# A change to a kernel

A Trainium2 kernel in Tile. Each change is traced through the code before it is run; then its result is given, and at the end why.

## The inputs

From the reference program:

~~~python
D_MODEL = 1024
BATCH = 1
SEQ = 512
DEPTH = 1
DEC_BATCH = 8
DEC_SEQ = 1
PAST_LEN = 1024
PAGE_SIZE = 128
SSM_W = D_MODEL // 2
SSM_GROUP = 16
SSM_GROUPS = SSM_W // SSM_GROUP
SSM_STATE = 64
HEAD_DIM = 64
N_HEADS = (D_MODEL - SSM_W) // HEAD_DIM
KV_HEADS = 2
Q_PER_KV = N_HEADS // KV_HEADS
NSA_W = N_HEADS * HEAD_DIM
MIX_W = SSM_W + NSA_W
KV_W = KV_HEADS * HEAD_DIM
CMP_BLOCK = 32
CMP_STRIDE = 16
CMP_HID = 2 * HEAD_DIM
SLC_BLOCK = 64
TOP_N = 16
N_LOCAL_BLOCKS = 2
WINDOW = 512
Q_BLOCK = 128
ROPE_THETA = 500000.0
ROPE_DIM = HEAD_DIM // 4
RMS_EPS = 1e-6
NEG_INF = -1e30
IN_W = 2 * SSM_W + 2 * NSA_W + 6 * KV_W + 3 * N_HEADS
IN_SPLITS = (SSM_W, 2 * SSM_W, 2 * SSM_W + NSA_W, 2 * SSM_W + 2 * NSA_W, 2 * SSM_W + 2 * NSA_W + 6 * KV_W)
kernel_name = 'hymba_s5_nsa_decode_step'
~~~

The reference program's inputs, by name, type and shape:

~~~text
x_prompt: float32 [1, 512, 1024]
x_sample: float32 [8, 1, 1024]
cache_kv: float32 [1, 80, 128, 4, 2, 64]
cache_win: float32 [1, 8, 512, 2, 2, 64]
state_ssm_re: float32 [1, 8, 32, 64]
state_ssm_im: float32 [1, 8, 32, 64]
page_table: int32 [8, 8]
norm_w: float32 [1, 1024]
w_in: float32 [1, 1024, 2840]
gate_b: float32 [1, 8, 3]
q_norm_w: float32 [1, 64]
k_norm_w: float32 [1, 3, 64]
cmp_pe: float32 [1, 2, 32, 64]
cmp_w1: float32 [1, 2, 2048, 128]
cmp_b1: float32 [1, 2, 128]
cmp_w2: float32 [1, 2, 128, 64]
ssm_lam_re: float32 [1, 32, 64]
ssm_lam_im: float32 [1, 32, 64]
ssm_log_step: float32 [1, 32]
ssm_b_re: float32 [1, 32, 64, 16]
ssm_b_im: float32 [1, 32, 64, 16]
ssm_c_re: float32 [1, 32, 16, 64]
ssm_c_im: float32 [1, 32, 16, 64]
ssm_d: float32 [1, 512]
w_glu: float32 [1, 512, 1024]
w_out: float32 [1, 1024, 1024]
~~~

## The kernel

This version passes the check below. Parts that the changes do not touch are left out, as marked.

~~~python
import math
from contextlib import ExitStack
import concourse.bass as bass
import concourse.tile as tile
from concourse import mybir
from concourse._compat import with_exitstack
F32 = mybir.dt.float32
F32R = mybir.dt.float32r
BF16 = mybir.dt.bfloat16
I32 = mybir.dt.int32
AF = mybir.ActivationFunctionType
ALU = mybir.AluOpType
AX = mybir.AxisListType
AFTER = mybir.DependencyInfo(mybir.DependencyClass.Sync, mybir.DependencyReason.DATA)
PSUM = bass.MemoryType.PSUM
DRAM = bass.MemoryType.DRAM
NEG = -1e30
EPS = 1e-6
NH, NP, NLD, NWH, NK, NK3, NS = 16, 5, 4, 8, 8, 2, 4
NWARM, NFILL = 9, 3
HW = 1040
KW = 576
C_ID, C_GRP, C_CAUS, C_CMASK, C_ROPE = 0, 128, 192, 320, 448
C_OK, C_OHB, C_ROPS, C_BLK, C_BASE, C_OHH, C_OHBT, C_DM, C_SEL = 512, 513, 545, 561, 577, 578, 586, 842, 858
NC_CST = 874
def dap(ap, off, dims):
    return bass.AP(tensor=ap.tensor, offset=ap.offset + off, ap=[list(d) for d in dims])
# ... lines 28 to 36 left out
):
    nc = tc.nc
    G, T = nc.gpsimd, nc.tensor
    class PsumFirst:
        def __init__(self, eng):
            self.eng = eng
        def __getattr__(self, name):
            f = getattr(self.eng, name)
            def call(*args, **kw):
                if any(getattr(a, "space", None) == PSUM for a in [*args[1:], *kw.values()]):
                    with tc.high_priority():
                        return f(*args, **kw)
                return f(*args, **kw)
            return call
    V, S = PsumFirst(nc.vector), PsumFirst(nc.scalar)
    big = ctx.enter_context(tc.tile_pool(name="big", bufs=1))
    sm = ctx.enter_context(tc.tile_pool(name="sm", bufs=1))
    dram = ctx.enter_context(tc.tile_pool(name="dram", bufs=1, space=DRAM))
    psum = ctx.enter_context(tc.tile_pool(name="psum", bufs=1, space=PSUM))
    cnt = [0]
    last = {}
    def nm(p):
        cnt[0] += 1
        return f"{p}{cnt[0]}"
    def ht(name, cols=1024, dt=F32, parts=128):
        return big.tile([parts, cols], dt, tag="H", name=nm(name), bufs=NH)
    def pt_(name, cols=1024, dt=F32, parts=128):
        return big.tile([parts, cols], dt, tag="P", name=nm(name), bufs=NP)
    def ld(name, cols=1024, dt=F32, parts=128):
        return big.tile([parts, cols], dt, tag="ld", name=nm(name), bufs=NLD)
    def wh(name, cols=1024):
        return big.tile([128, cols], F32R, tag="wh", name=nm(name), bufs=NWH)
    def st(shape, name, dt=F32, bufs=1, tag=None):
        n = nm(name)
        return sm.tile(shape, dt, tag=tag or n, name=n, bufs=bufs)
    def k2(name, cols=512, parts=128, dt=F32):
        return sm.tile([parts, cols], dt, tag="k2", name=nm(name), bufs=NK)
    def k3(name, cols=512, parts=128, dt=F32):
        return sm.tile([parts, cols], dt, tag="k3", name=nm(name), bufs=NK3)
    def k1(name, cols=128, parts=128, dt=F32):
        return sm.tile([parts, cols], dt, tag="k1", name=nm(name), bufs=NS)
    ROUTE = dict(a="a", tr="t", ac="c", ph="ph", qk="a", S="a", po="a", glu="a", wo="a", pc="a", pcv="a", pcT="t", pT="t", p2="c",
                 mixed="c", cmp="c", gpk="t", gx="t", gs="c", win="c", fin="c")
    BANKS = dict(a=3, t=2, c=2, ph=1)
    def pb(use):
        tag = ROUTE[use]
        return psum.tile([128, 512], F32, tag=tag, name=nm(tag), bufs=BANKS[tag])
    def split(hi, lo, src):
        S.copy(hi, src)
        last["split"] = V.tensor_tensor(lo, src, hi.bitcast(F32), op=ALU.subtract)
    def mm3(out, ah, al, bh, bl, start, stop):
        T.matmul(out, ah, bh, start=start, stop=False, skip_group_check=True)
        T.matmul(out, al, bh, start=False, stop=False, skip_group_check=True)
        T.matmul(out, ah, bl, start=False, stop=stop, skip_group_check=True)
    def run(*gens):
        for g in gens:
            for _ in g:
                pass
    def merge(*streams):
        done = [0] * len(streams)
        live = set(range(len(streams)))
        while live:
            i = min(live, key=lambda j: (done[j] + 0.5) / streams[j][1])
            done[i] += 1
            if next(streams[i][0], 0) == 0:
                live.discard(i)
    def chain(*gens):
        for g in gens:
            yield from g
    xts = [ht("x") for _ in range(4)]
    cst = st([128, NC_CST], "cst")
    nwr = k1("nwr", 128, 8)
    xs_in = pt_("xs", parts=8)
    sp = k1("sp", 128, 34)
    nc.gpsimd.dma_start(sp[0:16], lam_re.rearrange("o (a b) n -> (o a) (b n)", b=2))
# ... lines 112 to 114 left out
    nc.gpsimd.dma_start(ls, log_step.rearrange("o (a b) -> (o a) b", b=2))
    load_x = lambda i: nc.sync.dma_start(xts[i], x_prompt[0, 128 * i:128 * i + 128, :])
    nc.scalar.dma_start(nwr, norm_w.rearrange("o (a n) -> (o a) n", a=8))
    load_x(0)
# ... lines 119 to 124 left out
    def rstd_of(out, ssq, n, parts, cols):
        V.tensor_scalar(out, ssq, 1.0 / n, EPS, op0=ALU.mult, op1=ALU.add)
        return G.tensor_tensor(out, out, mhalf[:parts, :cols], op=ALU.pow)
    wz = k2("wz", 512, dt=BF16)
    V.memset(wz, 0.0)
    pw_ = pb("ph")
    def warm(n):
        for _ in range(n):
            T.matmul(pw_, wz[:, 0:128], wz, start=True, stop=True)
# ... lines 134 to 139 left out
    hTl = [ht("hTl", 1040, F32R) for _ in range(4)]
    h3 = lambda t: t.rearrange("p (k n) -> p k n", n=520)
    def hh(k):
        return hTh[k // 2][:, 520 * (k % 2):520 * (k % 2) + 520]
    def hl(k):
        return hTl[k // 2][:, 520 * (k % 2):520 * (k % 2) + 520]
# ... lines 146 to 148 left out
    S.copy(nwT, p[:, 0:8])
    xsq = [pt_("xsq"), pt_("xsq")]
    def square(eng, ss, xtile, parts):
        if eng is V:
            return V.scalar_tensor_tensor(xsq[1][:parts], xtile, 1.0, xtile, op0=ALU.mult, op1=ALU.mult, accum_out=ss)
        return S.activation(xsq[0][:parts], xtile, AF.Square, accum_out=ss)
    def x_transposes(j, banks, i):
        for k in range(8):
            o = 256 * (k // 4) + 128 * i
            last["xt"] = T.transpose(banks[k % 4][:, o:o + 128], xts[2 * j + i][:, 128 * k:128 * k + 128], ident)
    x_banks = lambda: [pb("ac"), pb("tr"), pb("ac"), pb("tr")]
    def x_split(j, banks, k):
        sl = slice(256 * j, 256 * j + 256)
        p = banks[k % 4][:, 256 * (k // 4):256 * (k // 4) + 256]
        h = S.mul(hh(k)[:, sl], p, nwT[:, k:k + 1])
        return h, V.scalar_tensor_tensor(hl(k)[:, sl], p, nwT[:, k:k + 1], hh(k)[:, sl].bitcast(F32), op0=ALU.mult, op1=ALU.subtract)
    rsd = st([128, 4], "rsd")
    rsT = st([128, 512], "rsT", tag="rsT")
    w_in2 = w_in[0]
    def prep(c0, n=256, cols=None, use=None):
        return list(prep_steps(c0, n, cols, use))[-1]
    def prep_load(c0, n=256, cols=None):
        v = lambda t: t.rearrange("p (k n) -> p k n", n=n)
        parts = []
        for k0, nk in (((0, 4), (4, 4)) if n == 256 else ((0, 3), (3, 3), (6, 2))):
            raw = ld("w", nk * n)
            src = w_in2[128 * k0:128 * (k0 + nk)].rearrange("(k p) n -> p k n", p=128)
            for o, c, m in cols or ((0, c0, n),):
                last["load"] = nc.sync.dma_start(v(raw)[:, :, o:o + m], src[:, :, c:c + m])
            parts.append((raw, k0, nk))
        return parts
    def prep_steps(c0, n=256, cols=None, use=None):
        v = lambda t: t.rearrange("p (k n) -> p k n", n=n)
        tiles = []
        parts = prep_load(c0, n, cols)
        yield
        for raw, k0, nk in parts:
            if use:
                use(v(raw), k0, nk)
            hi, lo = wh("whi", nk * n), wh("wlo", nk * n)
            split(hi, lo, raw)
            tiles += [(v(hi)[:, k], v(lo)[:, k]) for k in range(nk)]
        yield tiles
# ... lines 192 to 194 left out
    def w_split(k, n):
        raw, hi, lo = w0[k // 4]
        sl = slice(256 * (k % 4), 256 * (k % 4) + 256 * n)
        h = S.copy(hi[:, sl], raw[:, sl])
        return h, V.tensor_tensor(lo[:, sl], raw[:, sl], hi[:, sl].bitcast(F32), op=ALU.subtract)
# ... lines 200 to 216 left out
    def in_turn(*steps):
        for f in steps:
            with ExitStack() as s_:
                for i_ in tail:
                    s_.enter_context(tc.issue_after(i_.ins))
                new = f()
            tail[:] = list(new) if len(new) > 1 else tail if not new else [i_ for i_ in tail if i_.ins.engine != new[0].ins.engine] + list(new)
    pr = [None]
    def row_table(i):
        if i == 0:
            pr[0] = pb("ph")
        rb = k1("rb")
        c_ = V.tensor_copy(rb, rsd[:, i:i + 1].to_broadcast([128, 128]))
        T.transpose(pr[0][:, 128 * i:128 * i + 128], rb, ident)
        if i % 2:
            S.copy(rsT[:, 128 * i - 128:128 * i + 128], pr[0][:, 128 * i - 128:128 * i + 128])
        return (c_,)
    xsT = st([128, 64], "xsT", tag="xsT")
    def sample_scale():
        i_ = V.tensor_scalar(xs_in, xs_in, rs, None, op0=ALU.mult)
        p = pb("ph")
        for k in range(8):
            T.transpose(p[:, 8 * k:8 * k + 8], xs_in[:, 128 * k:128 * k + 128], ident[:8, :8])
        V.tensor_tensor(xsT.rearrange("p (k n) -> p k n", n=8), p[:, 0:64].rearrange("p (k n) -> p k n", n=8),
                        nwT.unsqueeze(2).to_broadcast([128, 8, 8]), op=ALU.mult)
        return (i_,)
    def sample_split():
        for kp in range(4):
            dst = h3(hTh[kp])[:, :, 512:520]
            p3 = xsT[:, 16 * kp:16 * kp + 16].rearrange("p (k n) -> p k n", n=8)
            S.copy(dst, p3)
            i_ = V.tensor_tensor(h3(hTl[kp])[:, :, 512:520], p3, dst.bitcast(F32), op=ALU.subtract)
        return (i_,)
# ... lines 250 to 257 left out
    def row_rstd():
        for i in (2, 3):
            last["pow"] = rstd_of(rsd[:, i:i + 1], ssd[i], 1024, 128, 1)
        return ()
# ... lines 262 to 268 left out
    def chan_mm(W, evac_b, evac_a, first=False):
        A = pb("a")
# ... lines 271 to 285 left out
        for c2 in range(2):
            csl = slice(128 * c2, 128 * c2 + 128)
            B = pb("a")
# ... lines 289 to 295 left out
    scr_u = dram.tile([512, 528], F32, name="scr_u")
    scr_y = dram.tile([512, 520], F32, name="scr_y")
    scr_k = dram.tile([4, 240, 128], F32, name="scr_k")
    with tc.issue_after(last["pow"].ins):
        nc.gpsimd.dma_start(scr_k[:, 128:240, :].rearrange("q p n -> p q n"), zt.rearrange("p (q n) -> p q n", q=4))
    U = []
# ... lines 302 to 304 left out
        def evac_b(c2, B):
            V.tensor_tensor(body(ts[c2])[:, 32:64, :], B[:, 0:256].rearrange("p (k s) -> p k s", s=8),
                            rsT[:, 256:512].rearrange("p (k s) -> p k s", s=8), op=ALU.mult)
            V.tensor_copy(ts[c2][:, 0:8], B[:, 256:264])
            V.tensor_copy(ts[c2][:, 520:528], B[:, 256:264])
        def evac_a(A):
            for c2 in range(2):
                V.tensor_tensor(body(ts[c2])[:, 0:32, :], A[:, c2].rearrange("p (k s) -> p k s", s=8),
                                rsT[:, 0:256].rearrange("p (k s) -> p k s", s=8), op=ALU.mult)
# ... lines 314 to 332 left out
    identb = st([128, 128], "identb", BF16)
    with tc.issue_after(last["x"].ins):
        V.tensor_copy(identb, ident)
    identr = st([128, 128], "identr", F32R)
    with tc.issue_after(last["x"].ins):
        V.tensor_copy(identr, ident)
    causb = st([128, 128], "causb", BF16)
    with tc.issue_after(last["x"].ins):
        V.tensor_copy(causb, cst[:, C_CAUS:C_CAUS + 128])
    cmaskb = st([128, 4, 32], "cmaskb", BF16)
    with tc.issue_after(last["x"].ins):
        V.tensor_copy(cmaskb.rearrange("p a b -> p (a b)"), cst[:, C_CMASK:C_CMASK + 128])
    kvt = [big.tile([128, 768], F32, tag="kv", name=f"kvt{i}", bufs=5) for i in range(4)]
    kvs = big.tile([8, 768], F32, tag="kv", name="kvs", bufs=5)
# ... lines 347 to 349 left out
    def rowset(i):
        if i < 4:
            return 128, kvt[i], qraw[i // 2][:, 512 * (i % 2):512 * (i % 2) + 512]
        return 8, kvs, qsr
    QKV = ((1024, 256), (1280, 256), (2048, 256), (2304, 256), (2560, 280))
    def put(i, c, src, copy):
        n, kv_, qk_ = rowset(i)
        if c < 2:
            copy(qk_[:, 256 * c:256 * c + 256], src[:, 0:256])
            return
        kd = c - 2
        copy(kv_[:, 256 * kd:256 * kd + 256], src[:, 0:256])
        if c == 4:
            if i < 4:
                V.scalar_tensor_tensor(gates[:, i, :], src[:, 256:280], rsd[:, i:i + 1], gb, op0=ALU.mult, op1=ALU.add)
            else:
                V.tensor_tensor(gates[:n, i, :], src[:, 256:280], gb[:n], op=ALU.add)
    def qkv_prep(c):
        n = QKV[c][1]
        pz = pb("ph")
        def use(raw, k0, nk):
            for k in range(k0, k0 + nk):
                q = k % 4
                T.matmul(pz[32 * q:32 * q + 8, :n], xsT[:, 8 * k:8 * k + 8], raw[:, k - k0], start=(k < 4), stop=(k >= 4),
                         skip_group_check=True, tile_position=(0, 32 * q))
        W = prep(*QKV[c], use=use)
# ... lines 376 to 381 left out
    def qkv_mm(c, W):
        n = QKV[c][1]
        for i in range(4):
            tsl = slice(128 * i, 128 * i + 128)
            if i % 2 == 0 or n > 256:
                acc = pb("a")
            o = 256 * (i % 2) if n == 256 else 0
            for k in range(8):
                mm3(acc[:, o:o + n], hh(k)[:, tsl], hl(k)[:, tsl], W[k][0], W[k][1], k == 0 and o == 0, k == 7)
            put(i, c, acc[:, o:o + n], lambda out, src: S.mul(out, src, rsd[:, i:i + 1]))
# ... lines 392 to 405 left out
    def part_of(n, w):
        j = 0 if so[0] + n * w <= HW else 1
        o = so[j]
        so[j] += n * w
        return ssm[j][:, o:o + n * w].rearrange("p (a b) -> p a b", b=w)
# ... lines 411 to 414 left out
    MAGIC = 12582912.0
# ... lines 416 to 420 left out
        V.tensor_scalar(n, n, MAGIC, None, op0=ALU.subtract)
# ... lines 422 to 424 left out
        V.tensor_scalar(n, n, 127.0, 8388608.0, op0=ALU.add, op1=ALU.mult)
# ... lines 426 to 429 left out
        V.scalar_tensor_tensor(out, out, 1.0, pw2.bitcast(F32), op0=ALU.add, op1=ALU.mult)
    exp_exact(dt_, spT[:, 34:50], t1, t2)
    V.tensor_tensor(nr, lr, dt_, op=ALU.mult)
    V.tensor_tensor(ang, li, dt_, op=ALU.mult)
    exp_exact(mag, nr, t1, t2)
    V.tensor_scalar(t2, ang, 1.0 / (2 * pi), MAGIC, op0=ALU.mult, op1=ALU.add)
    V.tensor_scalar(t2, t2, MAGIC, None, op0=ALU.subtract)
# ... lines 437 to 441 left out
    PIF = 3.1415925
    V.tensor_scalar(ur, t1, 1536.0, None, op0=ALU.add)
    V.tensor_scalar(ur, ur, 1536.0, None, op0=ALU.subtract)
    V.tensor_tensor(ui, t1, ur, op=ALU.subtract)
# ... lines 446 to 448 left out
    S.activation(cs, t2, AF.Sin, bias=hpi, scale=-1.0)
# ... lines 450 to 453 left out
    NE = 33
    UW = [st([128, 16, NE], "UW", bufs=2, tag="Ssl") for _ in range(2)]
# ... lines 456 to 458 left out
    V.tensor_tensor(gk(th_), ur.unsqueeze(2).to_broadcast([128, 16, NE]), kb, op=ALU.mult)
    V.tensor_scalar(tn, th_, 1.0 / (2 * pi), MAGIC, op0=ALU.mult, op1=ALU.add)
    V.tensor_scalar(tn, tn, MAGIC, None, op0=ALU.subtract)
# ... lines 462 to 464 left out
    V.tensor_tensor(gk(tn), ui.unsqueeze(2).to_broadcast([128, 16, NE]), kb, op=ALU.mult)
    V.tensor_tensor(th_, th_, tn, op=ALU.add)
# ... lines 467 to 470 left out
    V.tensor_tensor(ar, mag, cs, op=ALU.mult)
    V.tensor_tensor(ai, mag, sn, op=ALU.mult)
    V.tensor_tensor(den, lr, lr, op=ALU.mult)
    V.tensor_tensor(t1, li, li, op=ALU.mult)
    V.tensor_tensor(den, den, t1, op=ALU.add)
    V.reciprocal(den, den)
    V.tensor_scalar(nr, ar, 1.0, None, op0=ALU.subtract)
    V.tensor_tensor(t1, nr, lr, op=ALU.mult)
    V.tensor_tensor(t2, ai, li, op=ALU.mult)
    V.tensor_tensor(t1, t1, t2, op=ALU.add)
    V.tensor_tensor(fr, t1, den, op=ALU.mult)
    V.tensor_tensor(t1, ai, lr, op=ALU.mult)
    V.tensor_tensor(t2, nr, li, op=ALU.mult)
    V.tensor_tensor(t1, t1, t2, op=ALU.subtract)
    V.tensor_tensor(fi, t1, den, op=ALU.mult)
    def cmul(eng, orr, oi, xr, xi, yr, yi, s1, s2):
        eng.tensor_tensor(s1, xr, yr, op=ALU.mult)
        eng.tensor_tensor(s2, xi, yi, op=ALU.mult)
        eng.tensor_tensor(orr, s1, s2, op=ALU.subtract)
        eng.tensor_tensor(s1, xr, yi, op=ALU.mult)
        eng.tensor_tensor(s2, xi, yr, op=ALU.mult)
        eng.tensor_tensor(oi, s1, s2, op=ALU.add)
# ... lines 493 to 503 left out
    V.tensor_tensor(mag8, mag, mag, op=ALU.mult)
    V.tensor_tensor(mag8, mag8, mag8, op=ALU.mult)
    V.tensor_tensor(mag8, mag8, mag8, op=ALU.mult)
# ... lines 507 to 525 left out
    h0 = h09[:, :, 0:8, :]
# ... lines 527 to 545 left out
    def ssm_tables(sq):
        gs = slice(4 * sq, 4 * sq + 4)
        P_ = pt_("P")
        Pr, Pi, pt1, pt2 = P_[:, 0:512], P_[:, 512:1024], k2("pt"), k2("pt")
        def v4(t):
            return t.rearrange("p (g s c) -> p g s c", s=8, c=16)
        def pw4(t, e0):
            return t[:, e0:e0 + 8, gs].rearrange("p e g -> p g e").unsqueeze(3).to_broadcast([128, 4, 8, 16])
        def c4(t):
            return t[:, gs].unsqueeze(2).to_broadcast([128, 4, 8, 16])
        V.tensor_tensor(v4(pt1), pw4(pwr, 1), c4(bbr), op=ALU.mult)
        V.tensor_tensor(v4(pt2), pw4(pni, 1), c4(bbi), op=ALU.mult)
        V.tensor_tensor(Pr, pt1, pt2, op=ALU.add)
        V.tensor_tensor(v4(pt1), pw4(pwr, 1), c4(bbi), op=ALU.mult)
        V.tensor_tensor(v4(pt2), pw4(pwi, 1), c4(bbr), op=ALU.mult)
        V.tensor_tensor(Pi, pt1, pt2, op=ALU.add)
# ... lines 562 to 565 left out
        WX = pt_("WX")
# ... lines 567 to 587 left out
        WY = pt_("WY")
        w1_, w2_ = k2("wt"), k2("wt")
        V.tensor_tensor(v4(w1_), pw4(pwr, 0), c4(CTr), op=ALU.mult)
        V.tensor_tensor(v4(w2_), pw4(pni, 0), c4(CTi), op=ALU.mult)
        V.tensor_tensor(WY[:, 0:512], w1_, w2_, op=ALU.add)
        V.tensor_tensor(v4(w1_), pw4(pni, 0), c4(CTr), op=ALU.mult)
        V.tensor_tensor(v4(w2_), pw4(pwr, 0), c4(CNi), op=ALU.mult)
        V.tensor_tensor(WY[:, 512:1024], w1_, w2_, op=ALU.add)
        E = k2("E").rearrange("p (a g k) -> p a g k", a=2, k=64)
# ... lines 597 to 604 left out
    def ssm_run(sq, tabs):
        gs = slice(4 * sq, 4 * sq + 4)
        WX, WY, E = tabs
        S.copy(coef.rearrange("p (g k) -> p g k", k=64)[:, :, 1:64], mag8[:, gs].unsqueeze(2).to_broadcast([128, 4, 63]))
        X = k2("Xc", 576).rearrange("p (a g n) -> p a g n", a=2, n=72)
# ... lines 610 to 621 left out
        A, B, C = p4(ga[:, 0:512]), p4(ga[:, 512:1024]), p4(gc)
# ... lines 623 to 627 left out
        TT = pt_("TT")
# ... lines 629 to 632 left out
        V.tensor_tensor(A, B, ebc(0), op=ALU.mult)
        V.tensor_tensor(C, B, ebc(1), op=ALU.mult)
        HB = k2("HB", 584).rearrange("p (a g n) -> p a g n", a=2, n=73)
# ... lines 636 to 641 left out
        py = [pb("tr"), pb("tr")]
# ... lines 643 to 673 left out
        for part in range(2):
# ... lines 675 to 680 left out
        for part, dp, dsm in ((0, sre_p, sre_s), (1, sim_p, sim_s)):
# ... lines 682 to 684 left out
        n, kv_, q_ = rowset(i)
# ... lines 686 to 699 left out
        V.tensor_tensor(hd, hd, nw_, op=ALU.mult)
# ... lines 701 to 712 left out
        V.tensor_tensor(x1, r_[0], r_[1], op=ALU.subtract)
# ... lines 714 to 724 left out
    sg = [[ht("sg"), ht("sg")] for _ in range(2)]
    sgv = lambda j, ct: sg[j][ct // 2][:, 512 * (ct % 2):512 * (ct % 2) + 512]
    sgS = [st([128, 4, 8], "sgS") for _ in range(2)]
    def gate_prep(i):
        j, wc = i // 2, i % 2
        if j == 0:
            return prep(512 + 256 * wc)
        return prep(0, 256, [(128 * r2 + 64 * g, 1536 + 64 * (4 * g + 2 * wc + r2), 64) for r2 in range(2) for g in range(2)])
    def gate_mm(i, W):
        j, wc = i // 2, i % 2
        def evac_b(c2, B):
            V.tensor_tensor(sgv(j, 2 * wc + c2)[:, 256:512], B[:, 0:256], rsT[:, 256:512], op=ALU.mult)
            S.copy(sgS[j][:, 2 * wc + c2], B[:, 256:264])
        def evac_a(A):
            V.tensor_tensor(sg[j][wc].rearrange("p (c n) -> p c n", c=2)[:, :, 0:256], A,
                            rsT[:, 0:256].unsqueeze(1).to_broadcast([128, 2, 256]), op=ALU.mult)
        yield from chan_mm(W, evac_b, evac_a)
    def silu2(z, th):
        S.activation(th, z, AF.Tanh, scale=0.5)
        V.scalar_tensor_tensor(z, th, 1.0, z, op0=ALU.add, op1=ALU.mult)
    def silu_gates(j):
        for ct in range(4):
            silu2(sgv(j, ct), k3("th"))
            yield 1
    def ssm_all():
        tab = ssm_tables(0)
        yield 1
        for sq in range(4):
            nxt = ssm_tables(sq + 1) if sq < 3 else None
            yield 1
            ssm_run(sq, tab)
            tab = nxt
            yield 1
        ssm_states()
    def dense():
# ... lines 760 to 768 left out
        W0 = qp(0)
        with tc.issue_after(last["load"].ins):
            for b in range(8):
                nc.sync.dma_start(pti[:, b:b + 1], dap(page_table, 8 * b, [[1, 8], [0, 16], [1, 1]]))
# ... lines 773 to 786 left out
        qkv_mm(1, W1)
        Wg.append(gate_prep(1))
        norm_rope(4, False)
        yield 1
        run(gate_mm(0, Wg[0]))
        Wg.append(gate_prep(2))
        norm_rope(0, False)
        norm_rope(1, False)
        yield 1
        run(gate_mm(1, Wg[1]))
        Wg.append(gate_prep(3))
        norm_rope(2, False)
        norm_rope(3, False)
        yield 1
        run(gate_mm(2, Wg[2]))
# ... lines 802 to 804 left out
    merge((dense(), 10), (ssm_all(), 12))
    QB = st([128, 4, 2, 32], "QB", tag="CNi")
    V.memset(QB, 0.0)
    KN = st([128, 2, 8], "KN")
    p = pb("tr")
    qsv = k3("qsv", 512, 8).rearrange("p (r g d) -> p r g d", r=4, g=2)
    V.tensor_copy(qsv, qsr.rearrange("p (g r d) -> p r g d", g=2, d=64))
    for r in range(4):
        T.transpose(p[:, 8 * r:8 * r + 8], qsv[:, r].rearrange("p g d -> p (g d)"), ident[:8, :8])
    for kd in range(2):
        T.transpose(p[:, 32 + 8 * kd:40 + 8 * kd], kvs[:, 256 * (kd + 1):256 * (kd + 1) + 128], ident[:8, :8])
    qv = p[:, 0:32].rearrange("p (r a b) -> p a b r", r=4, b=2)
    for g in range(2):
        for b2 in range(2):
            V.tensor_copy(QB[64 * g:64 * g + 64, :, b2, 4 * g:4 * g + 4], qv[64 * g:64 * g + 64, :, b2, :])
    V.tensor_copy(KN.rearrange("p k b -> p (k b)"), p[:, 32:48])
    QT = [[ht("QT", 1024, F32R) for _ in range(2)] for _ in range(2)]
    KT = [[ht("KT", 1024, F32R) for _ in range(2)] for _ in range(2)]
    QTv = lambda g, r: QT[g][r // 2][:, 512 * (r % 2):512 * (r % 2) + 512]
    KTv = lambda g, a: KT[g][a].rearrange("p (k n) -> p k n", k=2)
    def qk_tile(i):
        _, kv_, q_ = rowset(i)
        qs = pt_("qs", 1024, F32R).rearrange("p (h a d) -> p h a d", a=2, d=64)
        qh = q_.rearrange("p (h d) -> p h d", d=64)
        S.copy(qs[:, :, 0, :], qh)
        V.tensor_tensor(qs[:, :, 1, :], qh, qs[:, :, 0, :].bitcast(F32), op=ALU.subtract)
        ks = pt_("ks", 1024, F32R).rearrange("p (k g a e d) -> p k g a e d", k=2, g=2, a=2, d=64)
        for kd in range(2):
            kz = kv_[:, 256 * kd + 256:256 * kd + 384].rearrange("p (g d) -> p g d", g=2).unsqueeze(2).to_broadcast([128, 2, 2, 64])
            S.copy(ks[:, kd, :, 0], kz)
            V.tensor_tensor(ks[:, kd, :, 1], kz, ks[:, kd, :, 0].bitcast(F32), op=ALU.subtract)
        for g in range(2):
            p = pb("qk")
            for r in range(4):
                T.transpose(p[:, 128 * r:128 * r + 128].bitcast(F32R), qs[:, 4 * g + r].rearrange("p a d -> p (a d)"), identr)
            for hf in range(2):
                S.copy(QT[g][hf].rearrange("p (h n) -> p h n", n=512)[:, :, 128 * i:128 * i + 128],
                       p[:, 256 * hf:256 * hf + 256].rearrange("p (h n) -> p h n", n=128))
            p = pb("qk")
            for kd in range(2):
                for a in range(2):
                    T.transpose(p[:, 256 * a + 128 * kd:256 * a + 128 * kd + 128].bitcast(F32R),
                                ks[:, kd, g, a].rearrange("p e d -> p (e d)"), identr)
            for a in range(2):
                S.copy(KTv(g, a)[:, :, 128 * i:128 * i + 128],
                              p[:, 256 * a:256 * a + 256].rearrange("p (k n) -> p k n", n=128))
            yield 1
    yTh, yTl, wg = [], [], []
    mixS = st([128, 8, 8], "mixS", tag="xsT")
    def load_y():
        for q in range(4):
            raw = k2("yT", 520)
            nc.sync.dma_start(raw, scr_y[128 * q:128 * q + 128])
            if q % 2 == 0:
                yTh.append(ht("yTh", 1040, F32R))
                yTl.append(ht("yTl", 1040, F32R))
            sl = slice(520 * (q % 2), 520 * (q % 2) + 520)
            split(yTh[q // 2][:, sl], yTl[q // 2][:, sl], raw)
    def glu_prep(ct):
        raw, hi, lo = pt_("wg"), ht("wgh", 1024, F32R), ht("wgl", 1024, F32R)
        rv = raw.rearrange("p (k a n) -> p k a n", a=2, n=128)
        for a in range(2):
            nc.sync.dma_start(rv[:, :, a, :], w_glu[0, :, 512 * a + 128 * ct:512 * a + 128 * ct + 128]
                              .rearrange("(k p) n -> p k n", p=128))
        split(hi, lo, raw)
        return hi, lo
    def glu(ct, hi, lo):
        y = lambda t, k, a, n: t[k // 2][:, 520 * (k % 2) + a:520 * (k % 2) + a + n]
        nat = sgv(0, ct).rearrange("p (k t) -> p t k", t=8)
        for n, t0 in ((264, 0), (256, 4)):
            A = [None, None]
            bank = pb("glu")
            for a in (1, 0):
                if n == 264 and a == 0:
                    bank = pb("glu")
                A[a] = bank[:, 256 * a:256 * a + 256] if n == 256 else bank[:, 0:264]
                for k in range(4):
                    wsl = slice(256 * k + 128 * a, 256 * k + 128 * a + 128)
                    o = 66 * t0
                    mm3(A[a], hi[:, wsl], lo[:, wsl], y(yTh, k, o, n), y(yTl, k, o, n), k == 0 and (n == 264 or a == 1), k == 3)
                yield 1
            th = k2("th", 264)
# ... lines 887 to 893 left out
    def load_w1(tile_):
        r = [[tile_("W1r") for _ in range(2)] for _ in range(2)]
        for kd in range(2):
            for a in range(2):
                nc.sync.dma_start(r[kd][a].rearrange("p (j h) -> p j h", h=128),
                                  cmp_w1[0, kd, 1024 * a:1024 * a + 1024].rearrange("(j r) h -> r j h", r=128))
        return r
# ... lines 901 to 905 left out
    GC = math.sqrt(2.0 / math.pi)
    def gelu2(out, pin, n, bias):
        xb, x2 = k3("gx"), k3("gx2")
        for kd in range(2):
            S.activation(xb[:, n * kd:n * kd + n], pin(kd), AF.Identity, bias=bias[:, kd:kd + 1])
        xx, yy = xb[:, :2 * n], x2[:, :2 * n]
        S.activation(yy, xx, AF.Square)
        V.tensor_scalar(yy, yy, 0.044715, 1.0, op0=ALU.mult, op1=ALU.add)
        V.tensor_tensor(yy, yy, xx, op=ALU.mult)
        S.activation(yy, yy, AF.Tanh, scale=GC)
        V.scalar_tensor_tensor(out, yy, 1.0, xx, op0=ALU.add, op1=ALU.mult)
    kcT = st([128, 2, 2, 32], "kcT", F32R)
    vbd = st([128, 2, 4, 64], "vbd", tag="Dm")
    W1h = [[None] * 2 for _ in range(2)]
    W1l = [[None] * 2 for _ in range(2)]
    def compress_prompt():
# ... lines 922 to 931 left out
        for kd in range(2):
            V.tensor_copy(XPv[kd][:, :, 64:66], peT[:, 16 * kd:16 * kd + 16].rearrange("p (a j) -> p j a", j=8))
        ch = pt_("ch")
        for kg in range(4):
            nc.sync.dma_start(ch[32 * kg:32 * kg + 32].rearrange("p (j d) -> p j d", d=64),
                              kvp_rows[:, 64 * kg:64 * kg + 64].rearrange("(c j) d -> c j d", j=16))
        for hf in range(2):
# ... lines 939 to 941 left out
            for kd in range(2):
                V.tensor_copy(XPv[kd][:, 4 * hf:4 * hf + 4, 0:64],
                              p.rearrange("p (j k n) -> p j k n", k=2, n=64)[:, :, kd, :])
        ph = pb("cmp")
        for kd in range(2):
            for jp in range(8):
                for a in range(2):
                    for c in range(2):
                        o = 128 * jp + 64 * c
                        T.matmul(ph[64 * c:64 * c + 64, 65 * kd:65 * kd + 65], W1r[kd][a][:, o:o + 64], XPv[kd][:, jp, a:a + 65],
                                 start=(kd == 0 and jp == 0 and a == 0), stop=(jp == 7 and a == 1), skip_group_check=True,
                                 tile_position=(0, 64 * c))
            yield 1
        V.tensor_tensor(hb, ph[:, 64:130:65], b1T, op=ALU.add)
        hidp = k1("hidp")
        gelu2(hidp, lambda kd: ph[:, 65 * kd:65 * kd + 64], 64, hb)
        V.memset(vbd, 0.0)
        pk = pb("cmp")
        for e in range(2):
            T.matmul(pk[64 * e:64 * e + 64, 0:64], w2[:, 0, :], hidp[:, 0:64], start=True, stop=True, tile_position=(0, 64 * e))
        kcs = k1("kcs", 64)
        S.mul(kcs, pk[:, 0:64], 0.5)
        V.tensor_copy(kcT[:, :, 0, :], kcs.rearrange("p (g c) -> p g c", g=2))
        V.tensor_tensor(kcT[:, :, 1, :], kcs.rearrange("p (g c) -> p g c", g=2), kcT[:, :, 0, :].bitcast(F32), op=ALU.subtract)
        pk = pb("cmp")
        for r in range(4):
            for g in range(2):
                T.matmul(pk[32 * r:32 * r + 32, 64 * g:64 * g + 64], hidp[:, 64 + 32 * g:64 + 32 * g + 32], w2[:, 1, :],
                         start=(g == 0), stop=(g == 1), skip_group_check=True, tile_position=(0, 32 * r))
        for r in range(4):
            sl = slice(32 * r, 32 * r + 32)
            S.mul(vbd[sl, :, r, :], pk[sl, 0:128].rearrange("p (g d) -> p g d", g=2), 0.5)
        yield 1
    sg4 = [t.rearrange("p (r n) -> p r n", n=512) for t in sg[1]]
    after_qk, after_pv = [], []
    def attention(i):
        n = 128 * (i + 1)
        qsl = slice(128 * i, 128 * i + 128)
        den_ = st([128, 3, 8], "den", bufs=2, tag="den")
        cf = st([128, 8, 3], "cf", bufs=2, tag="cf")
        onorm = k2("onorm")
        pc = pb("pc")
        pc4 = pc.rearrange("p (h a c) -> p h a c", a=2, c=32)
        for h in range(8):
            T.matmul(pc4[:, h], QTv(h // 4, h % 4)[:, qsl], kcT[:, h // 4], start=(h == 0), stop=False, skip_group_check=True)
        T.matmul(pc4[:, :, 0], identb, cmaskb[:, i:i + 1, :].to_broadcast([128, 8, 32]), start=False, stop=True,
                 skip_group_check=True)
        pcs = k2("pcs", 256).rearrange("p (h c) -> p h c", c=32)
        V.tensor_reduce(pcs, pc.rearrange("p (h a c) -> p h c a", a=2, c=32), axis=AX.X, op=ALU.add)
        mxc = st([128, 8], "mxc", bufs=2, tag="mxc")
        V.tensor_reduce(mxc, pcs, axis=AX.X, op=ALU.max)
        V.tensor_tensor(pcs, pcs, mxc.unsqueeze(2).to_broadcast([128, 8, 32]), op=ALU.subtract)
        S.activation(pcs, pcs, AF.Exp)
        V.tensor_reduce(den_[:, 0, :], pcs, axis=AX.X, op=ALU.add)
        pcT = k2("pcT", 256)
        def gated(g, oT):
            hs_ = slice(4 * g, 4 * g + 4)
            cg = cf[:, hs_, :]
            V.reciprocal(den_[:, :, hs_], den_[:, :, hs_])
            V.tensor_tensor(cg, gates[:, i, :].rearrange("p (h k) -> p h k", k=3)[:, hs_], den_.rearrange("p k h -> p h k")[:, hs_],
                            op=ALU.mult)
            if i == 0:
                V.tensor_scalar(cg[:, :, 0:1], cg[:, :, 0:1], cst[:, C_OK:C_OK + 1], None, op0=ALU.mult)
            p2 = pb("p2")
            for r in range(4):
                T.transpose(p2[:, 128 * r:128 * r + 128], oT[:, 128 * r:128 * r + 128], ident)
            pcv = pb("pcv")
            T.matmul(pcv[:, 0:256], pcT[:, 128 * g:128 * g + 128], vbd[:, g].rearrange("p r d -> p (r d)"), start=True, stop=True)
            tt = k2("tt").rearrange("p (r b d) -> p r b d", b=2, d=64)
            V.tensor_tensor(tt, p2.rearrange("p (r b d) -> p r b d", b=2, d=64),
                            cg[:, :, 1:3].unsqueeze(3).to_broadcast([128, 4, 2, 64]), op=ALU.mult)
            ov = onorm.rearrange("p (r g d) -> p r g d", g=2, d=64)[:, :, g, :]
            V.tensor_tensor(ov, pcv[:, 0:256].rearrange("p (r d) -> p r d", d=64),
                            cg[:, :, 0:1].to_broadcast([128, 4, 64]), op=ALU.mult)
            G.tensor_tensor(ov, ov, tt[:, :, 0, :], op=ALU.add)
            G.tensor_tensor(ov, ov, tt[:, :, 1, :], op=ALU.add)
            if g == 1:
                after_pv.append(mixed)
        def mixed():
            p = pb("mixed")
            for r in range(4):
                T.transpose(p[:, 128 * r:128 * r + 128], onorm[:, 128 * r:128 * r + 128], ident)
            for hf in range(2):
                o = sg4[hf][:, :, qsl]
                V.scalar_tensor_tensor(o, p[:, 256 * hf:256 * hf + 256].rearrange("p (r n) -> p r n", n=128), 0.5, o,
                                       op0=ALU.mult, op1=ALU.mult)
        for g in range(2):
            P = []
            for r in range(4):
                mx = st([128, 2], "mx", bufs=4, tag="mx")
                pS = []
                for brs in ([slice(0, 2)] if n <= 256 else [slice(0, 1), slice(1, 2)]):
                    m = brs.stop - brs.start
                    bank = pb("S").rearrange("p (b n) -> p b n", b=m)[:, :, :n]
                    for a in range(2):
                        T.matmul(bank, QTv(g, r)[:, qsl], KTv(g, a)[:, brs, :n], start=(a == 0), stop=False, skip_group_check=True)
                    T.matmul(bank[:, :, n - 128:n], identb, causb.unsqueeze(1).to_broadcast([128, m, 128]), start=False, stop=True,
                             skip_group_check=True)
                    pS += [bank[:, b] for b in range(m)]
                    V.tensor_reduce(mx[:, brs], bank, axis=AX.X, op=ALU.max, negate=True)
                prv = pt_("P").rearrange("p (b n) -> p b n", b=2)
                for br in range(2):
                    S.activation(prv[:, br, :n], pS[br], AF.Exp, bias=mx[:, br:br + 1],
                                 accum_out=den_[:, 1 + br, 4 * g + r:4 * g + r + 1])
                P.append(prv)
                yield 1
            if i == 3:
                if g == 0:
                    load_y()
                else:
                    wg.append(glu_prep(0))
            if g == 0:
                p = pb("pcT")
                for g_ in range(2):
                    T.transpose(p[:, 128 * g_:128 * g_ + 128], pcs[:, 4 * g_:4 * g_ + 4].rearrange("p r c -> p (r c)"), ident)
                S.copy(pcT, p[:, 0:256])
            if after_qk:
                after_qk.pop()()
                yield 1
            po = pb("po")
            behind = []
            for kt in range(i + 2):
                if kt <= i:
                    pTs = []
                    for br in range(2):
                        p = pb("pT")
                        for r in range(4):
                            T.transpose(p[:, 128 * r:128 * r + 128], P[r][:, br, 128 * kt:128 * kt + 128], ident)
                        pT = k2("pT")
                        pTs.append((pT, S.copy(pT, p)))
                    behind.append(pTs)
                if kt:
                    with tc.high_priority():
                        for br in range(2):
                            c0 = 256 * (1 + br) + 128 + 64 * g
                            mm = T.matmul(po[64 * br:64 * br + 64, :], kvt[kt - 1][:, c0:c0 + 64], behind[kt - 1][br][0],
                                          start=(kt == 1), stop=(kt == i + 1), tile_position=(0, 64 * br))
                            if br == 0:
                                tc.add_manual_dep(mm.ins, behind[kt - 1][1][1].ins.name, AFTER, reason="pair of column tiles")
# ... lines 1081 to 1084 left out
            while after_pv:
                after_pv.pop()()
            after_qk.append(lambda g=g, oT=oT: gated(g, oT))
    snew = st([64, 8], "snew")
    gr3 = st([64, 4, 3], "gr3")
    idx = st([128, 8, 4], "idx", I32)
    ckv = cache_kv[0].rearrange("f (a j) k g d -> (f a) (j k g d)", j=2)
    XT = {}
    def sample_setup():
        pn = pb("cmp")
        for pr_ in range(4):
            for b2 in range(2):
                T.matmul(pn[32 * b2:32 * b2 + 32, 2 * pr_:2 * pr_ + 2], QB[:, pr_, b2, :], KN[:, :, 2 * pr_ + b2], start=True,
                         stop=True, skip_group_check=True, tile_position=(0, 32 * b2))
        V.tensor_copy(snew, pn[0:64, 0:8])
        pg = pb("cmp")
        for pr_ in range(4):
            T.matmul(pg[0:64, 24 * pr_:24 * pr_ + 24], cst[:8, C_OHBT + 64 * pr_:C_OHBT + 64 * pr_ + 64], gates[:8, 4, :],
                     start=True, stop=True, skip_group_check=True)
        grow = k1("grow", 96, 64).rearrange("p (a k h) -> p a k h", k=3, h=8)
        V.tensor_tensor(grow, pg[0:64, 0:96].rearrange("p (a h k) -> p a k h", h=8, k=3),
                        cst[:64, C_OHH:C_OHH + 8].unsqueeze(1).unsqueeze(1).to_broadcast([64, 4, 3, 8]), op=ALU.mult)
        V.tensor_reduce(gr3, grow, axis=AX.X, op=ALU.add)
        with tc.issue_after(last["nr"].ins):
            for jq in range(4):
                V.tensor_scalar(idx[:, :, jq], pti, 64.0, cst[:, C_BASE:C_BASE + 1], op0=ALU.mult, op1=ALU.add)
                if jq:
                    V.tensor_scalar(idx[:, :, jq], idx[:, :, jq], float(jq), None, op0=ALU.add)
        for kd in range(2):
            for n_ in ("h", "l"):
                XT[kd, n_] = st([128, 2, 258], "XT", F32R, tag="U", bufs=4)
                with tc.issue_after(last["nr"].ins):
                    V.memset(XT[kd, n_][:, :, 256:258].bitcast(F32), 0.0)
    def gather_pair(pr_, out):
        Vs = [ht("Vs") for _ in range(2)]
        Vs = [t.rearrange("p (j n) -> p j n", n=128) for t in Vs]
        Ssl = st([128, 513], "Ssl", bufs=2, tag="Ssl")
        with tc.issue_after(last["nr"].ins):
            V.memset(Ssl[64:128, 512:513], NEG)
        V.tensor_copy(Ssl[0:64, 512:513], snew[:, 2 * pr_:2 * pr_ + 1])
        ph = pb("ph")
        ph3 = ph.rearrange("p (k n) -> p k n", k=2)
        kTs = []
        gts = {}
        def load(jq):
            pk2 = pb("gpk")
            gts[jq] = []
            for b2 in range(2):
                gt_ = ld("kvg")
                G.indirect_dma_start(out=gt_, out_offset=None, in_=ckv,
                                     in_offset=bass.IndirectOffsetOnAxis(ap=idx[:, 2 * pr_ + b2, jq:jq + 1], axis=0))
                gf = gt_.rearrange("p (j n) -> p j n", n=512)
                G.tensor_copy(Vs[b2][:, 2 * jq:2 * jq + 2, :], gf[:, :, 384:512])
# ... lines 1138 to 1140 left out
                for j in range(2):
                    o = 256 * b2 + 128 * j
                    T.transpose(pk2[:, o:o + 128], gf[:, j, 256:384], ident)
                gts[jq].append(xr_)
            kT = k2("kT")
            kTs.append((kT, (S.copy if jq % 2 else V.tensor_copy)(kT, pk2)))
        def transposed(jq, kd):
            p = pb("gx")
            for g in range(2):
                for b2 in range(2):
                    o = 256 * kd + 128 * g
                    T.transpose(p[:, 256 * g + 128 * b2:256 * g + 128 * b2 + 128], gts[jq][b2][:, o:o + 128], ident)
            xh, xl = XT[kd, "h"], XT[kd, "l"]
            p3 = p.rearrange("p (n e) -> p e n", e=2)
            S.copy(xh[:, :, 0:256], p3)
            V.tensor_tensor(xl[:, :, 0:256], p3, xh[:, :, 0:256].bitcast(F32), op=ALU.subtract)
        def scores(jq):
            pS1 = pb("gs")
            with tc.high_priority():
                for j in range(2):
                    for b2 in range(2):
                        o = 64 * j + 32 * b2
                        mm = T.matmul(pS1[o:o + 32, 0:256], QB[:, pr_, b2, :], kTs[jq - 1 + j][0][:, 256 * b2:256 * b2 + 256],
                                      start=True, stop=True, skip_group_check=True, tile_position=(0, o))
                        if j == 0:
                            tc.add_manual_dep(mm.ins, kTs[jq][1].ins.name, AFTER, reason="four column tiles")
            V.tensor_copy(Ssl[:, 256 * (jq // 2):256 * (jq // 2) + 256], pS1[:, 0:256])
        def products(jq, kd):
            xh, xl = XT[kd, "h"], XT[kd, "l"]
            for part in range(3):
                for e in range(2):
                    wsl = slice(128 * (4 * e + jq), 128 * (4 * e + jq) + 128)
                    for a in range(2):
                        T.matmul(ph3[:, kd], (W1l if part == 1 else W1h)[kd][a][:, wsl], (xl if part == 2 else xh)[:, e, a:a + 256],
                                 start=(jq == 0 and kd == 0 and part == 0 and e == 0 and a == 0),
                                 stop=(jq == 3 and part == 2 and e == 1 and a == 1), skip_group_check=True)
                if part:
                    yield 1
# ... lines 1179 to 1254 left out
        V.tensor_scalar(pcn, Scm, rc0, None, op0=ALU.mult)
# ... lines 1256 to 1275 left out
        V.tensor_tensor(s4, s4, tie.unsqueeze(1).unsqueeze(3).to_broadcast([128, 4, 16, 8]), op=ALU.add)
# ... lines 1277 to 1282 left out
        S.activation(Ssl, Ssl, AF.Exp, bias=nmx[:, 0:1], accum_out=sm_[:, 0:1])
        S.activation(Swn, Swn, AF.Exp, bias=nmx[:, 1:2], accum_out=sm_[:, 1:2])
# ... lines 1285 to 1346 left out
    def wo_rows(raw, half, c0, n):
        rv = raw.rearrange("p (k n) -> p k n", n=n)
        if half == 0:
            nc.scalar.dma_start(rv, w_out[0, 0:512, c0:c0 + n].rearrange("(k p) n -> p k n", p=128))
        else:
            for g in range(2):
                o = 512 + 256 * g
                nc.scalar.dma_start(rv[64 * g:64 * g + 64], w_out[0, o:o + 256, c0:c0 + n].rearrange("(r d) n -> d r n", d=64))
    ys = pt_("ys", 1024, F32, 8)
    def wo_load(q):
        W = [None] * 2
        for half in (1, 0):
            raw = pt_("wo") if q < 2 else ld("wo")
            hi, lo = (ht("woh", 1024, F32R), ht("wol", 1024, F32R)) if q % 2 else (wh("woh"), wh("wol"))
            wo_rows(raw, half, 256 * q, 256)
            split(hi, lo, raw)
            W[half] = hi, lo, raw
        return W
    def wo_sample(q, W):
        pz = pb("ph")
        for half in range(2):
            raw = W[half][2]
            for k4 in range(4):
                T.matmul(pz[32 * k4:32 * k4 + 8, 0:256], mixS[:, 4 * half + k4], raw[:, 256 * k4:256 * k4 + 256], start=(half == 0),
                         stop=(half == 1), skip_group_check=True, tile_position=(0, 32 * k4))
        o = ys[:, 256 * q:256 * q + 256]
        for k4 in range(4):
            V.tensor_tensor(o, pz[32 * k4:32 * k4 + 8, 0:256], o, op=ALU.add)
# ... lines 1375 to 1395 left out
    def mix_split(j):
        mixh[j], mixl[j] = ht("mixh", 1024, F32R), ht("mixl", 1024, F32R)
        split(mixh[j], mixl[j], mix[j])
    def shift_window(bs):
        with tc.issue_after(last["att"].ins):
            for b in bs:
                nc.scalar.dma_start(win_sample[0, b, 0:511].rearrange("s k g d -> s (k g d)"),
                                    cw[b, 1:512].rearrange("s k g d -> s (k g d)"))
# ... lines 1404 to 1407 left out
    def sample_pair(pr_):
        g = gather_pair(pr_, gat[pr_])
        f = finish_pair(pr_ - 1, gat[pr_ - 1], win[pr_ - 1]) if pr_ else iter(())
        for i_, _ in enumerate(g):
            yield 1
            if i_ % 2:
                next(f, 0)
        yield from f
        yield from window_scores(pr_, win[pr_])
# ... lines 1417 to 1441 left out
    def sample():
        yield from compress_prompt()
        for i in range(4):
            yield from sample_pair(i)
        wo_first.extend(wo_load(0))
        yield from finish_pair(3, gat[3], win[3])
# ... lines 1448 to 1450 left out
    W = [wo_first, wo_load(1)]
# ... lines 1452 to 1458 left out
_INS = ['x_prompt', 'x_sample', 'cache_kv', 'cache_win', 'state_ssm_re', 'state_ssm_im', 'page_table',
# ... lines 1460 to 1462 left out
_OUTS = [((1, 512, 1024), 'float32'), ((8, 1, 1024), 'float32'), ((1, 1, 512, 4, 2, 64), 'float32'),
# ... lines 1464 to 1499 left out
def kernel(**inputs):
# ... lines 1501 to 1507 left out
    for name, a in [(n, inputs[n]) for n in _INS] + [("constants", _constants())]:
        a = _np.ascontiguousarray(a)
        arrays[f"in_{name}_dram"] = a
        args.append(nc.dram_tensor(f"in_{name}_dram", a.shape, _mybir.dt.from_np(a.dtype), kind="ExternalInput").ap())
    for i, (shape, dtype) in enumerate(_OUTS):
        dt = _mybir.dt.from_np(_np.dtype(dtype))
        args.append(nc.dram_tensor(f"out_{i}_dram", shape, dt, kind="ExternalOutput").ap())
# ... lines 1515 to 1519 left out
~~~

## The check

Each version is built for the chip and then run in the instruction-level simulator with its race detector on. The run must end, and the outputs must be finite and agree with the reference within bounds. A version can fail by a data race, a semaphore race, a deadlock, NaN or inf, wrong values, a read of memory that it has not written, or a refusal by the build. The simulator fills memory that was never written with NaN and refuses most reads of bytes that still belong to an earlier tile. Tile gives a tile its slot at its first write; tiles of one tag take their slots in the order in which the code first writes them, while other ready work may be reordered; a deadlock over slots is found when the kernel is built.

## Change 1, to the kernel above

~~~diff
--- before.py
+++ after.py
@@ -77,7 +77,7 @@
         return sm.tile([parts, cols], dt, tag="k1", name=nm(name), bufs=NS)
     ROUTE = dict(a="a", tr="t", ac="c", ph="ph", qk="a", S="a", po="a", glu="a", wo="a", pc="a", pcv="a", pcT="t", pT="t", p2="c",
                  mixed="c", cmp="c", gpk="t", gx="t", gs="c", win="c", fin="c")
-    BANKS = dict(a=3, t=2, c=2, ph=1)
+    BANKS = dict(a=4, t=2, c=1, ph=1)
     def pb(use):
         tag = ROUTE[use]
         return psum.tile([128, 512], F32, tag=tag, name=nm(tag), bufs=BANKS[tag])
@@ -820,14 +820,13 @@
     V.tensor_copy(KN.rearrange("p k b -> p (k b)"), p[:, 32:48])
     QT = [[ht("QT", 1024, F32R) for _ in range(2)] for _ in range(2)]
     KT = [[ht("KT", 1024, F32R) for _ in range(2)] for _ in range(2)]
-    QTv = lambda g, r: QT[g][r // 2][:, 512 * (r % 2):512 * (r % 2) + 512]
+    QTv = lambda g, r, a: QT[g][a][64 * (r % 2):64 * (r % 2) + 64, 512 * (r // 2):512 * (r // 2) + 512]
     KTv = lambda g, a: KT[g][a].rearrange("p (k n) -> p k n", k=2)
     def qk_tile(i):
         _, kv_, q_ = rowset(i)
-        qs = pt_("qs", 1024, F32R).rearrange("p (h a d) -> p h a d", a=2, d=64)
-        qh = q_.rearrange("p (h d) -> p h d", d=64)
-        S.copy(qs[:, :, 0, :], qh)
-        V.tensor_tensor(qs[:, :, 1, :], qh, qs[:, :, 0, :].bitcast(F32), op=ALU.subtract)
+        qs = pt_("qs", 1024, F32R)
+        S.copy(qs[:, 0:512], q_)
+        V.tensor_tensor(qs[:, 512:1024], q_, qs[:, 0:512].bitcast(F32), op=ALU.subtract)
         ks = pt_("ks", 1024, F32R).rearrange("p (k g a e d) -> p k g a e d", k=2, g=2, a=2, d=64)
         for kd in range(2):
             kz = kv_[:, 256 * kd + 256:256 * kd + 384].rearrange("p (g d) -> p g d", g=2).unsqueeze(2).to_broadcast([128, 2, 2, 64])
@@ -835,8 +834,10 @@
             V.tensor_tensor(ks[:, kd, :, 1], kz, ks[:, kd, :, 0].bitcast(F32), op=ALU.subtract)
         for g in range(2):
             p = pb("qk")
-            for r in range(4):
-                T.transpose(p[:, 128 * r:128 * r + 128].bitcast(F32R), qs[:, 4 * g + r].rearrange("p a d -> p (a d)"), identr)
+            for a in range(2):
+                for h in range(2):
+                    o = 512 * a + 256 * g + 128 * h
+                    T.transpose(p[:, 256 * a + 128 * h:256 * a + 128 * h + 128].bitcast(F32R), qs[:, o:o + 128], identr)
             for hf in range(2):
                 S.copy(QT[g][hf].rearrange("p (h n) -> p h n", n=512)[:, :, 128 * i:128 * i + 128],
                        p[:, 256 * hf:256 * hf + 256].rearrange("p (h n) -> p h n", n=128))
@@ -982,8 +983,13 @@
         onorm = k2("onorm")
         pc = pb("pc")
         pc4 = pc.rearrange("p (h a c) -> p h a c", a=2, c=32)
-        for h in range(8):
-            T.matmul(pc4[:, h], QTv(h // 4, h % 4)[:, qsl], kcT[:, h // 4], start=(h == 0), stop=False, skip_group_check=True)
+        for h in range(0, 8, 2):
+            for a in range(2):
+                for e in range(2):
+                    g, r, rows = h // 4, h % 4 + e, slice(64 * e, 64 * e + 64)
+                    T.matmul(pc4[:, h + e] if a == 0 else pc4[:, h + e, 0], QTv(g, r, a)[:, qsl],
+                             kcT[rows, g] if a == 0 else kcT[rows, g, 0], start=(h == 0 and a == 0 and e == 0), stop=False,
+                             skip_group_check=True, tile_position=(64 * e, 0))
         T.matmul(pc4[:, :, 0], identb, cmaskb[:, i:i + 1, :].to_broadcast([128, 8, 32]), start=False, stop=True,
                  skip_group_check=True)
         pcs = k2("pcs", 256).rearrange("p (h c) -> p h c", c=32)
@@ -1027,24 +1033,31 @@
                                        op0=ALU.mult, op1=ALU.mult)
         for g in range(2):
             P = []
-            for r in range(4):
-                mx = st([128, 2], "mx", bufs=4, tag="mx")
-                pS = []
+            for h in range(2):
+                mx = [st([128, 2], "mx", bufs=4, tag="mx") for _ in range(2)]
+                prv = [pt_("P").rearrange("p (b n) -> p b n", b=2) for _ in range(2)]
                 for brs in ([slice(0, 2)] if n <= 256 else [slice(0, 1), slice(1, 2)]):
                     m = brs.stop - brs.start
-                    bank = pb("S").rearrange("p (b n) -> p b n", b=m)[:, :, :n]
-                    for a in range(2):
-                        T.matmul(bank, QTv(g, r)[:, qsl], KTv(g, a)[:, brs, :n], start=(a == 0), stop=False, skip_group_check=True)
-                    T.matmul(bank[:, :, n - 128:n], identb, causb.unsqueeze(1).to_broadcast([128, m, 128]), start=False, stop=True,
-                             skip_group_check=True)
-                    pS += [bank[:, b] for b in range(m)]
-                    V.tensor_reduce(mx[:, brs], bank, axis=AX.X, op=ALU.max, negate=True)
-                prv = pt_("P").rearrange("p (b n) -> p b n", b=2)
-                for br in range(2):
-                    S.activation(prv[:, br, :n], pS[br], AF.Exp, bias=mx[:, br:br + 1],
-                                 accum_out=den_[:, 1 + br, 4 * g + r:4 * g + r + 1])
-                P.append(prv)
-                yield 1
+                    banks = [pb("S").rearrange("p (b n) -> p b n", b=m)[:, :, :n] for _ in range(2)]
+                    with tc.high_priority():
+                        for part in range(3):
+                            for e in range(2):
+                                T.matmul(banks[e], QTv(g, 2 * h + e, int(part == 1))[:, qsl],
+                                         KTv(g, int(part == 2))[64 * e:64 * e + 64, brs, :n], start=(part == 0), stop=False,
+                                         skip_group_check=True, tile_position=(64 * e, 0))
+                    for e in range(2):
+                        T.matmul(banks[e][:, :, n - 128:n], identb, causb.unsqueeze(1).to_broadcast([128, m, 128]), start=False,
+                                 stop=True, skip_group_check=True)
+                    for e in range(2):
+                        V.tensor_reduce(mx[e][:, brs], banks[e], axis=AX.X, op=ALU.max, negate=True)
+                        for br in range(brs.start, brs.stop):
+                            o = 4 * g + 2 * h + e
+                            S.activation(prv[e][:, br, :n], banks[e][:, br - brs.start], AF.Exp, bias=mx[e][:, br:br + 1],
+                                         accum_out=den_[:, 1 + br, o:o + 1])
+                    yield 1
+                if n <= 256:
+                    yield 1
+                P += prv
             if i == 3:
                 if g == 0:
                     load_y()
~~~

### Trace

1. The diff, hunk by hunk.
 - `BANKS`: tag `a` goes from 3 to 4 banks, `c` from 2 to 1; `t` = 2 and `ph` = 1 stay.
 - `QTv` gains an index `a` and returns 64 partitions.
 - `qk_tile`: `qs` becomes 512 high columns then 512 low columns, and the query transposes are re-indexed.
 - Compressed scores: K=128 matmuls become pairs at `tile_position=(64 * e, 0)`, all into the one bank `pc`.
 - Selected/window scores: heads go in pairs, two `S` banks, two `mx`, two `P` tiles, three row-tiled products, and more yields.

2. Bank total. Old 3+2+2+1 = 8, new 4+2+1+1 = 8. The Trainium skill's PSUM page gives 8 banks per partition, so the space fits. The question left is whether any user of `c` needs two banks alive together.

3. Query layout. For a=1, g=1, h=1 the transpose reads `qs` columns 512+256+128 = 896 to 1023, the low parts of heads 6 and 7. It writes `p` columns 384 to 511. The copy with hf=1 puts them in `QT[1][1]` at 512+128i. `QTv(1, 3, 1)` reads partitions 64:128 at 512 + query, which is head 7 low. For a=0, g=0, h=0, heads 0 and 1 high land at `QT[0][0]` column 128i, and `QTv(0, 0, 0)` reads partitions 0:64. Indices agree, and for all four i the 512 query columns are written.

4. Key layout. `ks[:, kd, :, 0]` receives `kz`, broadcast over e, so transposed keys stand in partitions 0:64 and again in 64:128. Slice `64 * e` of `KTv(g, a)` is therefore a full key copy. The parts give qh·kh, ql·kh and qh·kl. The old form gave those plus ql·kl, a term of the order of the product of two rounding residues. No wrong value arises from this.

5. Compressed keys. `pk[64 * e ...]` is written for e=0,1, so `kcT` holds both copies, high and low. With a=0 the output `pc4[:, h + e]` is [128,2,32] against `kcT[rows, g]` [64,2,32]; with a=1 it is [128,32] against [64,32]. The reduction over the a axis sums qh·kh + ql·kh and qh·kl. `start` is true only for h=0, a=0, e=0, clearing the bank bits once. Values agree if the matmuls are serialized.

6. Row tiles. Are two row tiles writing one bank? At h=0: (0,0) writes `pc4[:, 0]`, then (64,0) writes `pc4[:, 1]`. Both outputs lie in `pc`, in all four quadrants. The skill's PSUM page says different row tiles may not access one bank at the same time and that software must order them; TensorE queue order does not prevent the overlap, and the TensorE page states that differing row groups run concurrently. Nothing printed adds a wait such as the `AFTER` dependencies used for column tiles. This is a bank conflict, met when the built program runs.

7. `S` banks. Here e=0 writes `banks[0]` and e=1 writes `banks[1]`, so each row tile has its own bank through the three parts. The mask matmul with `identb` uses all 128 rows and so shares row groups with both predecessors. No conflict of the step 6 kind is found between the two row-tile streams.

8. `P` and `mx` slots. Each h writes first `prv[0]`, then `prv[1]`; over h=0,1 that is four `P` tiles held until the value products, with NP = 5, as many as before. `mx` takes two per h of four slots and each is read out by the exponentials. `a` holds `pc` only until `pcs`, then two or four `S` banks in order, each read before its successor is written. No cycle is visible here.

9. Users of `c` with one slot. `sample_setup` evacuates `pn` before `pg` is first written. `compress_prompt` reads `ph` into `hb` and `hidp` before `pk`, and the first `pk` is read into `kcs` before the second. `gated` reads `p2` into `tt`, and `mixed` follows it. These close. `finish_pair` and `window_scores` are largely left out and stay undecided.

10. Another user is `x_banks = lambda: [pb("ac"), pb("tr"), pb("ac"), pb("tr")]`. `ROUTE` sends `ac` to `c`, so `banks[0]` and `banks[2]` are two tiles of a tag that now has one slot. In `x_transposes`, k=0 first writes `banks[0]`, k=2 first writes `banks[2]`, and k=4 writes `banks[0]` again at column 256. `banks[0]` is freed only after transposes k=0 and 4 for both i, and after `x_split` for k=0 and k=4. `banks[2]` cannot get a slot before then.

11. Can ready work get around that? Without further edges k=4 could be issued ahead of k=2, and the slot would free. But `x_split` returns its ACT and Vector instructions, the form that `in_turn` takes as `new`; `in_turn` places each step behind the previous one on each engine through `tc.issue_after`. If the steps run k=0,1,2,...,7, then the split of k=4 follows the split of k=2. The split of k=2 reads `banks[2]`, whose transpose waits for `banks[0]`, whose release waits for the split of k=4. That is a closed cycle. With two `c` banks both tiles live together and no cycle forms.

12. The call that lists these steps is in an omitted part, so its k order is not shown. The return pair and the helper point to a chained sequence, but do not prove it. An order finishing 0 and 4 before 2 and 6 would escape.

13. Weighing. Two faults stand: the two `ac` tiles on a one-slot tag, found when the kernel is built if the splits are chained in k order, and the row-tile conflict in `pc`, found only in the run. The build comes first. The likelier forecast is a slot deadlock, with the bank conflict as the second possibility should the omitted order avoid the cycle.

Verdict before the run: it deadlocks (chance of passing: 7 in 100).

### Result

The version deadlocked.

~~~text
DeadlockException: Deadlock detected!
Tile Swn528_3537 (needed by I-3559, InstMemset from kernel.py::49) is waiting for a slot of tag 'h0' of pool 'sm' (bufs=1); all of that tag's slots are held by h098_470.
Tile c46_142 (needed by I-146, InstMatmult from kernel.py::158) is waiting for a slot of tag 'c' of pool 'psum' (bufs=1); all of that tag's slots are held by c44_140.
Tile w134_684 (needed by I-685, InstDMACopy from kernel.py::177) is waiting for a slot of tag 'ld' of pool 'big' (bufs=4); all of that tag's slots are held by w32_124, w33_126, w59_277, w60_279.
Tile t54_231 (needed by I-235, InstMatmult from kernel.py::158) is waiting for a slot of tag 't' of pool 'psum' (bufs=2); all of that tag's slots are held by t45_141, t47_143.
If the tiles on a line above must be live at the same time, raise bufs= for their tag or give some of them another tag.
  line 1528, in kernel: with _tile.TileContext(nc, schedule_with_timeline_sim=True) as tc:
~~~

## Trying a fix

Steps 10 and 11 found it: `c46_142`, the second "ac" bank, waits for the one `c` slot held by `c44_140`; `t54_231` behind `t45_141` and `t47_143` likely follows. `banks[2]` moves to the widened tag `a`. Step 6's row-tile conflict in `pc` is mended too.

~~~diff
--- before.py
+++ after.py
@@ -157,5 +157,5 @@
             o = 256 * (k // 4) + 128 * i
             last["xt"] = T.transpose(banks[k % 4][:, o:o + 128], xts[2 * j + i][:, 128 * k:128 * k + 128], ident)
-    x_banks = lambda: [pb("ac"), pb("tr"), pb("ac"), pb("tr")]
+    x_banks = lambda: [pb("ac"), pb("tr"), pb("a"), pb("tr")]
     def x_split(j, banks, k):
         sl = slice(256 * j, 256 * j + 256)
@@ -982,17 +982,19 @@
         cf = st([128, 8, 3], "cf", bufs=2, tag="cf")
         onorm = k2("onorm")
-        pc = pb("pc")
-        pc4 = pc.rearrange("p (h a c) -> p h a c", a=2, c=32)
+        pc = [pb("pc") for _ in range(2)]
+        pc4 = [t[:, 0:256].rearrange("p (h a c) -> p h a c", a=2, c=32) for t in pc]
         for h in range(0, 8, 2):
             for a in range(2):
                 for e in range(2):
                     g, r, rows = h // 4, h % 4 + e, slice(64 * e, 64 * e + 64)
-                    T.matmul(pc4[:, h + e] if a == 0 else pc4[:, h + e, 0], QTv(g, r, a)[:, qsl],
-                             kcT[rows, g] if a == 0 else kcT[rows, g, 0], start=(h == 0 and a == 0 and e == 0), stop=False,
+                    T.matmul(pc4[e][:, h // 2] if a == 0 else pc4[e][:, h // 2, 0], QTv(g, r, a)[:, qsl],
+                             kcT[rows, g] if a == 0 else kcT[rows, g, 0], start=(h == 0 and a == 0), stop=False,
                              skip_group_check=True, tile_position=(64 * e, 0))
-        T.matmul(pc4[:, :, 0], identb, cmaskb[:, i:i + 1, :].to_broadcast([128, 8, 32]), start=False, stop=True,
-                 skip_group_check=True)
+        for e in range(2):
+            T.matmul(pc4[e][:, :, 0], identb, cmaskb[:, i:i + 1, :].to_broadcast([128, 4, 32]), start=False, stop=True,
+                     skip_group_check=True)
         pcs = k2("pcs", 256).rearrange("p (h c) -> p h c", c=32)
-        V.tensor_reduce(pcs, pc.rearrange("p (h a c) -> p h c a", a=2, c=32), axis=AX.X, op=ALU.add)
+        for e in range(2):
+            V.tensor_reduce(pcs[:, e:8:2], pc[e][:, 0:256].rearrange("p (h a c) -> p h c a", a=2, c=32), axis=AX.X, op=ALU.add)
         mxc = st([128, 8], "mxc", bufs=2, tag="mxc")
         V.tensor_reduce(mxc, pcs, axis=AX.X, op=ALU.max)
~~~

The four x banks now take one `c`, two `t` and one `a` slot, so all can live together, and the total stays at 8 banks. Tag `a` lends the slot it gained. Even and odd compressed heads fill separate banks, each cleared by its first matmul and read before its successor. The remaining risk is a left-out `win` or `fin` user that needs two `c` banks alive, or unprinted early `a` order. Chance of passing: 62 in 100.

The patched version passed the check.

The run confirms that four x banks fit as one `c`, two `t` and one `a` tile, and that no left-out user of `c` deadlocks on one slot. The patch cures the slot fault and keeps the change. It gives up one `a` slot during the x phase and a second while `pc` lives. The try's "read before its successor" holds for `pc` only of the next tile in the same slot: both `pc` banks are written before either is read. Restoring `a=3`, `c=2` in `BANKS` would give the two "ac" tiles their slots back, but it undoes that hunk of the change. The `pc` hunk was not tested alone, and the patched version was not run on a chip.

## Why change 1 failed

The rule comes from the message and the check: a tag with one slot cannot hold two tiles that must be live together. Before the change `BANKS` gave `c` two slots, one for each "ac" tile of `x_banks`, so within one list the order of the splits did not matter.

The `pc` hunk rests on another rule, from the Trainium skill's PSUM page: different row tiles may not access one bank at the same time, and software must keep them apart. Before the change each compressed-score product used all 128 rows, so no two row tiles wrote `pc`.

On a chip. The build stops while the instructions are being ordered, so no program exists and nothing reaches a chip.

The trace in hindsight. The forecast was right, and step 10 decided it. Step 10 holds. Two side remarks are wrong as written: step 1's "more yields", since each `g` still yields four times in the head loop for every `n`, and step 8's "each read before its successor is written", since the three parts write both `banks[0]` and `banks[1]` before either is read. Step 11's chained k order rests on left-out calls, as step 12 admits; the deadlock fits it but does not print the edge. The result settles step 12's doubt about an escaping order. The patched version keeps `c` = 1 and passes, which settles step 9's doubt over `finish_pair` and `window_scores`: they build and run with one slot. Step 6's second fault, two row tiles in the one bank `pc`, was not run, so whether the check reports it is not shown. The patched version does not have it: `pc[e]` gives each row tile its own bank, and each `identb` matmul uses all rows.

To carry over. When a PSUM tag loses a bank, follow every `pb` use routed to that tag, including ones far from the edited code, and count the tiles written before the first is released. Here one list took two tiles of the tag and returned to the first after writing the second.
